# A change to a kernel

A Trainium2 kernel in raw Bass. Each change is traced through the code before it is run; then its result is given, and at the end why.

## The inputs

From the reference program:

~~~python
D_MODEL = 1024
BATCH = 1
SEQ = 1024
DEPTH = 1
DEC_BATCH = 8
DEC_SEQ = 4
PAST_LEN = 256
PAGE_SIZE = 128
MIX_WIDTH = D_MODEL
M_HEADS = 4
M_HEAD_DIM = MIX_WIDTH // 2 // M_HEADS
M_WIDTH = M_HEADS * M_HEAD_DIM
M_CHUNK = 64
A_HEADS = 8
A_HEAD_DIM = (MIX_WIDTH - M_WIDTH) // A_HEADS
A_WIDTH = A_HEADS * A_HEAD_DIM
IDX_HEADS = 8
IDX_DIM = 64
TOPK_MAX = 256
Q_BLOCK = 128
ROPE_THETA = 500000.0
ROT_FRACTION = 4
D_FF = -(-8 * D_MODEL // (3 * 256)) * 256
ALPHA = (2 * DEPTH) ** 0.25
BETA = (8 * DEPTH) ** -0.25
LN_EPS = 1e-5
IN_SPLITS = (M_WIDTH, M_WIDTH, M_WIDTH, M_WIDTH, M_HEADS, M_HEADS,
             A_WIDTH, A_WIDTH, A_WIDTH,
             IDX_HEADS * IDX_DIM, IDX_DIM, IDX_HEADS)
IN_DIM = sum(IN_SPLITS)
kernel_name = "hymba_mlstm_dsa_deepnorm_step"
_drawn_inputs = setup_inputs
def setup_inputs(seed: int = 0) -> dict:
    key = jax.random.key(seed)
    ks = jax.random.split(key, 24)
    n_pages = PAST_LEN // PAGE_SIZE
    n_used = DEC_BATCH * n_pages
    n_pool = n_used + n_used // 4
    nrm = lambda k, shape, scale: jax.random.normal(k, shape, jnp.float32) * scale
    f_bias = jnp.linspace(3.0, 6.0, M_HEADS, dtype=jnp.float32)
    b_gate = jnp.concatenate([nrm(ks[10], (DEPTH, M_HEADS), 0.1),
                              f_bias[None, :] + nrm(ks[11], (DEPTH, M_HEADS), 0.1)], axis=-1)
    return {
        "x_prompt": nrm(ks[0], (BATCH, SEQ, D_MODEL), 1.0),
        "x_sample": nrm(ks[1], (DEC_BATCH, DEC_SEQ, D_MODEL), 1.0),
        "cache_k": nrm(ks[2], (DEPTH, n_pool, PAGE_SIZE, A_HEADS, A_HEAD_DIM), 1.0),
        "cache_v": nrm(ks[3], (DEPTH, n_pool, PAGE_SIZE, A_HEADS, A_HEAD_DIM), 1.0),
        "cache_kidx": nrm(ks[4], (DEPTH, n_pool, PAGE_SIZE, IDX_DIM), 1.0),
        "state_C": nrm(ks[5], (DEPTH, DEC_BATCH, M_HEADS, M_HEAD_DIM, M_HEAD_DIM), 0.1),
        "state_n": nrm(ks[6], (DEPTH, DEC_BATCH, M_HEADS, M_HEAD_DIM), 0.1),
        "state_m": nrm(ks[7], (DEPTH, DEC_BATCH, M_HEADS), 1.0),
        "page_table": jax.random.permutation(ks[8], n_pool)[:n_used].reshape(DEC_BATCH, n_pages).astype(jnp.int32),
        "w_in": nrm(ks[9], (DEPTH, D_MODEL, IN_DIM), D_MODEL ** -0.5),
        "b_gate": b_gate,
        "w_out": nrm(ks[12], (DEPTH, MIX_WIDTH, D_MODEL), MIX_WIDTH ** -0.5 * BETA),
        "ln1_g": 1.0 + nrm(ks[13], (DEPTH, D_MODEL), 0.05),
        "ln1_b": nrm(ks[14], (DEPTH, D_MODEL), 0.02),
        "w_gate": nrm(ks[15], (DEPTH, D_MODEL, D_FF), D_MODEL ** -0.5),
        "w_up": nrm(ks[16], (DEPTH, D_MODEL, D_FF), D_MODEL ** -0.5),
        "w_down": nrm(ks[17], (DEPTH, D_FF, D_MODEL), D_FF ** -0.5 * BETA),
        "ln2_g": 1.0 + nrm(ks[18], (DEPTH, D_MODEL), 0.05),
        "ln2_b": nrm(ks[19], (DEPTH, D_MODEL), 0.02),
    }
def setup_inputs(seed=0):
    import zlib
    import numpy as np
    out = dict(_drawn_inputs(seed))
    spreads = {}
    factors = {'ln1_b': 2.748, 'ln2_b': 2.846}
    for name, (base, spread) in spreads.items():
        noise = np.random.default_rng([zlib.crc32(name.encode()), seed]).standard_normal(out[name].shape)
        drawn = base * np.exp(spread * noise) if base else spread * noise
        out[name] = __import__('jax').numpy.asarray(drawn.astype(out[name].dtype))
    for name, factor in factors.items():
        out[name] = (out[name] * factor).astype(out[name].dtype)
    return out
~~~

## The kernel

This version passes the check below. Parts that the changes do not touch are left out, as marked.

~~~python
import concourse.bass as bass
from concourse import mybir
from contextlib import ExitStack
F32 = mybir.dt.float32
F32R = mybir.dt.float32r
I32 = mybir.dt.int32
ALU = mybir.AluOpType
ACT = mybir.ActivationFunctionType
P = 128
D = 1024
KD = D // P
SEQ = 1024
NB, NT = 8, 4
SMP = NB * NT
T = SEQ + SMP
TILES = SEQ // P + 1
# ... lines 17 to 26 left out
MF = FF // P
# ... lines 28 to 34 left out
RING = 6
# ... lines 36 to 38 left out
def rows(i):
    return SMP if i == LAST else P
def build(nc, x_prompt, x_sample, cache_k, cache_v, cache_kidx, state_C, state_n, state_m, page_table,
# ... lines 42 to 47 left out
    with ctx:
        def sem(name):
            return ctx.enter_context(nc.semaphore(name))
# ... lines 51 to 110 left out
        wsplit = [put(f"w_split{u}", at, 2 * KD * HALF, F32R).rearrange("p (s k n) -> p s k n", s=2, k=KD)
                  for u, at in enumerate((mixT_at, mkT_at))]
        wraw = [put(f"w_unit{u}", at, KD * HALF).rearrange("p (k n) -> p k n", k=KD)
                for u, at in enumerate((kT_at + 2048, iqT_at))]
# ... lines 115 to 128 left out
        PS = [ctx.enter_context(nc.psum_tensor(f"bank{i}", [P, 512], F32)) for i in range(8)]
        square_in = sem("square_in")
        const_in = sem("const_in")
        x_in = [sem(f"x_in{s}") for s in range(3)]
        x_low = sem("x_low")
# ... lines 134 to 137 left out
        wcol_in = sem("wcol_in")
        filled, freed = sem("filled"), sem("freed")
        roped, rope_step = sem("roped"), sem("rope_step")
        stored = [sem(f"stored{s}") for s in range(STG)]
        scored = sem("scored")
        causal_done = sem("causal_done")
        topk_step, topk_turn = sem("topk_step"), sem("topk_turn")
        zeroed = sem("zeroed")
        wsel_done = sem("wsel_done")
        masks_done = sem("masks_done")
        big = ["iq", "ak", "aq", "av", "mv", "mk", "mq", "mo"]
# ... lines 149 to 155 stand in the diff
                out.append(("tm", g, u, i))
# ... lines 157 to 163 stand in the diff
        jobs += [("kxT", q) for q in range(4)] + [("idxd", g) for g in range(2)] + [("scd",)]
        for g in ("ak", "aq", "av", "mv"):
            jobs += tm_jobs(g, 0, g in ("ak", "aq")) + tm_jobs(g, 1, g in ("ak", "aq"))
        jobs += [("gate", w, c) for w in range(2) for c in range(3)]
        for g in ("mk", "mq", "mo"):
            jobs += [("fm", g, m, c) for m in range(4) for c in range(3)]
        pos = {job: n for n, job in enumerate(jobs)}
        fm_no = {job: n for n, job in enumerate(j for j in jobs if j[0] == "fm")}
        unit_end = {}
        for n, j in enumerate(jobs):
            if j[0] == "tm" and j[1] != "ik":
# ... lines 175 to 177 left out
        staged = [j for j in jobs if j[0] == "tm"]
        stage_no = {j: s for s, j in enumerate(staged)}
        rope_jobs = [j for j in staged if j[1] in ("iq", "ik", "ak", "aq")]
        rope_no = {j: r for r, j in enumerate(rope_jobs)}
# ... lines 182 to 186 left out
        idx_jobs = [j for j in jobs if j[0] == "idx"]
        idx_no = {j: r for r, j in enumerate(idx_jobs)}
        turned_into = dict(iq=iqT, ik=kiT, ak=kT, aq=qT)
        def tile_cols(i):
            return slice(i * P, i * P + rows(i))
# ... lines 192 to 212 left out
        for n, (i, h) in enumerate(steps2):
# ... lines 214 to 243 left out
        for n, (i, h) in enumerate(steps2):
            turned_before[n + 1] = turned_before[n] + 1 + (widths[i] > 512)
        def pe_attention(pe):
            pe.wait_ge(freed, len(jobs))
            def scores(n):
                i, h = steps2[n]
                lo = 64 * (h % 2)
                if n >= 2:
                    pe.wait_ge(att_masked, steps_before(n))
                for c in range(-(-widths[i] // 512)):
                    wd = min(512, widths[i] - 512 * c)
                    mm = pe.matmul(scores_bank(n, c)[:, 0:wd], qT[lo:lo + 64, h // 2, tile_cols(i)],
                                   kT[lo:lo + 64, h // 2, 512 * c:512 * c + wd], start=True, stop=True)
# ... lines 257 to 300 left out
        def dve_attention(dve):
# ... lines 302 to 309 left out
            for what, n in schedule:
                if what == "scores":
# ... lines 312 to 317 left out
                    for c in range(nc_):
                        wd = min(512, widths[i] - 512 * c)
                        dve.tensor_tensor_reduce(weights_slot(n)[:, 512 * c:512 * c + wd], scores_bank(n, c)[:, 0:wd],
                                                 mask_of(i)[:, 512 * c:512 * c + wd], 1.0, -3e38, ALU.add, ALU.max,
                                                 m8[:, c:c + 1]).then_inc(neg_step, 1)
                    base = sum(-(-widths[a] // 512) + 1 for a, _ in steps2[:n])
# ... lines 324 to 376 left out
        def sp_attention(sp):
            sp.wait_ge(filled, len(jobs))
            for i in range(TILES):
                r = rows(i)
# ... lines 381 to 385 left out
            for i in range(TILES):
                sp.dma_start(mv_tm[0:rows(i), i, :], mv_dram[i * P:i * P + rows(i), :]).then_inc(mv_loaded, 16)
            for n, dst in enumerate((mkT, mixT[:, 0:4, :], moT)):
# ... lines 389 to 481 left out
        def dve_samples(dve):
            for g in range(2):
# ... lines 484 to 494 left out
                for h in range(AH):
                    lo = 64 * (h % 2)
                    src = PS[6 + g][lo:lo + 64, :].rearrange("p (b q n) -> p b q n", b=4, q=4)
                    c = dve.tensor_copy(qT[lo:lo + 64, h // 2, SEQ + 16 * g:SEQ + 16 * g + 16]
# ... lines 499 to 508 left out
        for word in (kT_at, work0):
            sets.append([put(f"spread_{word}_{r}", word + r * T, T) for r in range(3)])
# ... lines 511 to 574 left out
        def dve_rows(dve):
            dve.wait_ge(freed, pos["gate", 1, 2] + 1)
# ... lines 577 to 586 left out
            dve.tensor_tensor_scan(b_row, not_first, lf, 0.0, ALU.mult, ALU.add)
            dve.tensor_tensor_scan(m_row[:, 0:SEQ], lf[:, 0:SEQ], ig[:, 0:SEQ], 0.0, ALU.add, ALU.max)\
                .then_inc(row_step, 1)
            dve.wait_ge(m_in, 16)
            for b in range(NB):
                c = slice(SEQ + NT * b, SEQ + NT * b + NT)
                dve.tensor_tensor_scan(m_row[:, c], lf[:, c], ig[:, c], m_prev[0:MH, LAST + b:LAST + b + 1],
                                       ALU.add, ALU.max).then_inc(row_step, 1)
            step = 3 + NB
            dve.wait_ge(row_step, step)
# ... lines 597 to 599 left out
            dve.wait_ge(row_step, step + 1)
            dve.tensor_tensor(b_row, b_row, m_row, ALU.subtract).then_inc(row_step, 1)
            dve.wait_ge(row_step, step + 2)
            dve.tensor_tensor(g_row[:, 0:SEQ].rearrange("h (c t) -> h c t", t=P),
                              b_row[:, 0:SEQ].rearrange("h (c t) -> h c t", t=P),
                              m_prev[0:MH, 0:LAST].unsqueeze(2).to_broadcast([MH, LAST, P]), ALU.add)
            dve.tensor_tensor(g_row[:, SEQ:T].rearrange("h (c t) -> h c t", t=NT),
                              b_row[:, SEQ:T].rearrange("h (c t) -> h c t", t=NT),
                              m_prev[0:MH, LAST:LAST + NB].unsqueeze(2).to_broadcast([MH, NB, NT]), ALU.add)\
# ... lines 609 to 619 left out
        def pe_columns(pe):
# ... lines 621 to 626 left out
            for c in range(CK):
                pe.transpose(PS[3][0:rows(c), c * MH:(c + 1) * MH], a_row[:, tile_cols(c)], ident[0:MH, 0:MH])
# ... lines 629 to 631 left out
        def pe_mlstm(pe):
# ... lines 633 to 639 left out
            def scores(h, s):
# ... lines 641 to 644 left out
                for i, c in enumerate(range(4 * s, min(4 * s + 4, CK))):
                    r = rows(c)
# ... lines 647 to 731 left out
        def act_mlstm(act):
# ... lines 733 to 742 left out
            def weights(h):
                wt = sets[h % 2][0]
                act.wait_ge(wt_arg, h + 1)
                for c in range(CK):
                    r = rows(c)
# ... lines 748 to 828 left out
        def dve_mlstm(dve):
            def argument(h):
                wt = sets[h % 2][0]
                dve.wait_ge(bc_freed, 9 * h + 3)
                dve.tensor_tensor(wt[:, 0:SEQ].rearrange("p (c t) -> p c t", t=P),
                                  wt[:, 0:SEQ].rearrange("p (c t) -> p c t", t=P),
                                  causal_t.unsqueeze(1).to_broadcast([P, LAST, P]), ALU.add)
                dve.tensor_tensor(wt[0:SMP, SEQ:T], wt[0:SMP, SEQ:T], new_mask_t, ALU.add).then_inc(wt_arg, 1)
# ... lines 837 to 845 left out
            def carry(h, s):
                gb = sets[h % 2][1]
                for i in range(2):
# ... lines 849 to 851 left out
                    if s < 2:
                        for e in range(2):
# ... lines 854 to 859 left out
                            else:
                                dve.wait_ge(cs_step, LAST * h + c)
                                u = dve.scalar_tensor_tensor(
                                    out=state[:, c, :], in0=state[:, c - 1, :], scalar=gb[:, (c + 1) * P - 1:(c + 1) * P],
                                    in1=bank[:, 2 * e * P:(2 * e + 2) * P], op0=ALU.mult, op1=ALU.add)
# ... lines 865 to 867 left out
                    else:
                        for b in range(4):
                            t = SEQ + NT * (4 * i + b) + NT - 1
                            x = c_smp[:, h % 2, 4 * i + b, :]
                            u = dve.scalar_tensor_tensor(out=x, in0=x, scalar=gb[:, t:t + 1],
                                                         in1=bank[:, b * P:(b + 1) * P], op0=ALU.mult, op1=ALU.add)
                    u.then_inc(cs_done, 1)
            def denominator(h, s):
# ... lines 876 to 885 left out
                if s == 2:
# ... lines 887 to 891 left out
                    dve.tensor_tensor(n_h, n_h, PS[7][:, P:P + NB], ALU.add).then_inc(n_final, 1)
# ... lines 893 to 928 left out
        gain, bias_ = (put(f"norm_{n}", HS0 + 4 * T + r * D, D) for r, n in enumerate(("gain", "bias")))
        wds = ws.rearrange("p (s k n) -> p s k n", s=2, k=2)
        norms = {}
        for name in ("first", "second"):
            norms[name] = {s: sem(f"{name}_{s}") for s in
                           ("gb_in", "stat", "var_in", "std", "shift", "centred", "gained", "normed", "nT", "nput")}
# ... lines 935 to 942 left out
        d_ps, d_added = sem("d_ps"), sem("d_added")
# ... lines 944 to 946 left out
        MD = D // P
        GROUPS = MF // 2
        def sp_out(sp):
# ... lines 950 to 957 left out
            with sp.Fori(1, MD // 2) as j:
                load(j)
        def sp_x_back(sp):
            sp.wait_ge(mix_lo, KD)
            for i in range(TILES):
                src = x_prompt[0, i * P:(i + 1) * P, :] if i < LAST else x_sample.rearrange("b t d -> (b t) d")
                sp.dma_start(x_tm[0:rows(i), i, :], src).then_inc(x_back, 16)
# ... lines 965 to 967 left out
        def pe_out(pe):
            pe.sem_inc(y_ps, 6)
            pe.sem_inc(turned, 6)
# ... lines 971 to 982 left out
            def turn(j, u):
                pe.wait_ge(y_put, j * 6 + (6 + 3 * u + 3))
                for g in range(3):
                    pe.wait_ge(added, j * 6 + (3 * u + g + 1))
                    for i in range(4 * g, min(4 * g + 4, TILES)):
                        mm = pe.transpose(PS[6 + (3 * u + g) % 2][0:rows(i), (i % 4) * P:(i % 4 + 1) * P],
# ... lines 989 to 991 left out
            with pe.Fori(0, MD // 2 - 1) as j:
# ... lines 993 to 996 left out
            product(MD // 2 - 1, 1)
            turn(MD // 2 - 1, 0)
            turn(MD // 2 - 1, 1)
        def act_out(act):
            act.sem_inc(y_put, 6)
# ... lines 1002 to 1017 left out
            with act.Fori(0, MD // 2 - 1) as j:
# ... lines 1019 to 1022 left out
            high(MD // 2 - 1, 1)
            empty(MD // 2 - 1, 0)
            empty(MD // 2 - 1, 1)
        def dve_out(dve):
            dve.sem_inc(added, 2)
            dve.sem_inc(o_lo, 2)
# ... lines 1029 to 1031 left out
            def add(j, u):
                for g in range(3):
# ... lines 1034 to 1041 left out
                    dve.scalar_tensor_tensor(out=x, in0=x, scalar=float(ALPHA), in1=y, op0=ALU.mult, op1=ALU.add)\
                        .then_inc(added, 1)
            def stat(j, u):
                for g in range(3):
                    dve.wait_ge(added, j * 6 + (2 + 3 * u + g + 1))
                    for i in range(4 * g, min(4 * g + 4, TILES)):
                        s = dve.bn_stats(stats[0:rows(i), i, bass.ds(j * 12 + 6 * u, 6)],
                                         x_tm[0:rows(i), i, bass.ds(j * (2 * P) + u * P, P)])
# ... lines 1050 to 1058 left out
            with dve.Fori(0, MD // 2 - 1) as j:
                add(j, 0)
                low(j + 1, 0)
                stat(j, 0)
                add(j, 1)
                low(j + 1, 1)
                stat(j, 1)
            add(MD // 2 - 1, 0)
            stat(MD // 2 - 1, 0)
            add(MD // 2 - 1, 1)
            stat(MD // 2 - 1, 1)
        NEEDS = [-(-(c + 1) * CH // P) for c in range(3)]
        def dve_x1(dve):
# ... lines 1072 to 1074 left out
            dve.wait_ge(col_stat, MD)
            for i in range(TILES):
                r = rows(i)
# ... lines 1078 to 1080 left out
            dve.tensor_scalar(rstd, moments[:, :, 1], float(EPS), None, ALU.add).then_inc(nm["var_in"], 1)
# ... lines 1082 to 1084 left out
            for i in range(TILES + 2):
                if i < TILES:
                    r = rows(i)
# ... lines 1088 to 1090 left out
                if i >= 2:
                    for g in range(2):
# ... lines 1093 to 1095 left out
                        hi, lo = (xs[:, s, 4 * g:4 * g + 4, tile_cols(i - 2)] for s in range(2))
                        dve.tensor_copy(hi, x).then_inc(x1_hi, 1)
                        dve.wait_ge(x1_hi, n + 1)
                        dve.tensor_tensor(lo, x, hi.bitcast(F32), ALU.subtract).then_inc(x1_lo, 1)
# ... lines 1100 to 1102 left out
        def pe_x1(pe, n):
            nm = norms["first"]
            i, g = divmod(n, 2)
            r = rows(i)
# ... lines 1107 to 1113 left out
        def act_x1(act):
            nm = norms["first"]
            act.wait_ge(nm["gb_in"], 32)
            for n in range(2 * TILES):
                i, g = divmod(n, 2)
                act.wait_ge(nm["nT"], n + 1)
                for k in range(4):
                    m = 4 * g + k
                    a = act.activation(y_acc[:, m, tile_cols(i)], PS[6 + n % 2][:, k * P:k * P + rows(i)], ACT.Identity,
                                       bias=bias_col[:, m:m + 1], scale=gain_col[:, m:m + 1])
                a.then_inc(nm["nput"], 1)
        def sp_ffn(sp):
# ... lines 1126 to 1134 left out
            with sp.Fori(0, GROUPS - 1) as g:
# ... lines 1136 to 1139 left out
            gate(GROUPS - 1, 1)
            sp.wait_ge(wd_lo, GROUPS)
            sp.dma_start(wdraw, wd[:, 2 * (GROUPS - 1):2 * GROUPS, :]).then_inc(wd_in, 16)
        def pe_down(pe, g, s, n, d, c):
            pe.wait_ge(d_added, g * (3 * MD) + (n + 1))
            for k in range(2):
                for a, b in PARTS:
                    mm = pe.matmul(PS[6 + n % 2][:, 0:CH], wds[:, a, k, d * P:(d + 1) * P],
                                   hs[:, 2 * s + k, b, c * CH:(c + 1) * CH],
                                   start=(k == 0 and (a, b) == PARTS[0]), stop=(k == 1 and (a, b) == PARTS[-1]))
            mm.then_inc(d_ps, 1)
        def dve_add(dve, g, n, d, c):
            y = y_acc[:, d, c * CH:(c + 1) * CH]
            dve.wait_ge(d_ps, g * (3 * MD) + (3 * MD + n + 1))
            dve.tensor_tensor(y, y, PS[6 + n % 2][:, 0:CH], ALU.add).then_inc(d_added, 1)
        def pe_ffn(pe):
# ... lines 1156 to 1175 left out
            def down(g, s):
                pe.wait_ge(wd_lo, g + 2)
                pe.wait_ge(h_lo2, g * 6 + 6)
                for d in range(MD):
                    for c in range(3):
                        pe_down(pe, g, s, 3 * d + c, d, c)
# ... lines 1182 to 1187 left out
            with pe.Fori(0, (GROUPS - 3) // 2) as j:
                body(j * 2 + 1, 1)
                body(j * 2 + 2, 0)
            body(GROUPS - 2, 1)
            body(GROUPS - 1, 0)
# ... lines 1193 to 1196 left out
        def act_ffn(act):
# ... lines 1198 to 1203 left out
            def high_down(g):
                act.wait_ge(wd_in, g * 16 + 16)
                act.wait_ge(d_ps, g * (3 * MD) + 3 * MD)
# ... lines 1207 to 1214 left out
            with act.Fori(0, GROUPS - 1) as g:
                body(g)
            body(GROUPS - 1, True)
        def dve_ffn(dve):
# ... lines 1219 to 1231 left out
            def add(g):
                for d in range(MD):
                    for c in range(3):
                        dve_add(dve, g, 3 * d + c, d, c)
            def body(g, s):
                hide(g, 0, s)
                add(g - 1)
# ... lines 1239 to 1244 left out
            with dve.Fori(0, (GROUPS - 3) // 2) as j:
                body(j * 2 + 1, 1)
                body(j * 2 + 2, 0)
            body(GROUPS - 2, 1)
            body(GROUPS - 1, 0)
        def pool_ffn(pool):
# ... lines 1251 to 1253 left out
            def low_down(g):
                pool.wait_ge(wd_hi, g + 1)
                pool.tensor_tensor(wds[:, 1], wdraw, wds[:, 0].bitcast(F32), ALU.subtract).then_inc(wd_lo, 1)
            pool.sem_inc(g_lo, 1)
            pool.sem_inc(wd_lo, 1)
            low(0, 0)
            with pool.Fori(0, GROUPS - 1) as g:
                low(g, 1)
                low(g + 1, 0)
                low_down(g)
            low(GROUPS - 1, 1)
# ... lines 1265 to 1277 stand in the diff
                        pe.wait_ge(nm["nput"], n - 3)
                    for k in range(4):
                        mm = pe.transpose(PS[n % 4][0:rows(i), k * P:(k + 1) * P], y_acc[:, 4 * g + k, tile_cols(i)], ident)
# ... lines 1281 to 1287 stand in the diff
        def act_y(act):
            nm = norms["second"]
            def centre(tiles):
                act.wait_ge(nm["shift"], tiles.stop)
                for i in tiles:
                    r = rows(i)
                    act.activation(y_tm[0:r, i, :], y_tm[0:r, i, :], ACT.Identity, bias=moments[0:r, i, 0:1],
                                   scale=rstd[0:r, i:i + 1]).then_inc(nm["centred"], 1)
            for c in range(3):
                for n in range(2 * BATCHES[c].start, 2 * BATCHES[c].stop):
                    i, g = divmod(n, 2)
                    act.wait_ge(nm["nT"], n + 1)
                    act.activation(y_tm[0:rows(i), i, 512 * g:512 * g + 512], PS[n % 4][0:rows(i), :], ACT.Copy)\
# ... lines 1301 to 1305 left out
        def dve_y(dve):
            nm = norms["second"]
            step = 0
            dve.memset(moments, 1.0).then_inc(nm["stat"], 1)
            def stat(c):
                nonlocal step
                for i in BATCHES[c]:
                    r = rows(i)
# ... lines 1314 to 1317 left out
                step += 2 if step == 0 else 1
                dve.wait_ge(nm["stat"], step)
                for i in BATCHES[c]:
                    r = rows(i)
                    s = dve.bn_aggr(moments[0:r, i, :], stats[0:r, i, 0:12])
                s.then_inc(nm["stat"], 1)
                step += 1
                dve.wait_ge(nm["stat"], step)
                t = slice(BATCHES[c].start, BATCHES[c].stop)
                dve.tensor_scalar(rstd[:, t], moments[:, t, 1], float(EPS), None, ALU.add).then_inc(nm["var_in"], 1)
                dve.wait_ge(nm["std"], c + 1)
                dve.reciprocal(rstd[:, t], rstd[:, t]).then_inc(nm["stat"], 1)
                step += 1
                dve.wait_ge(nm["stat"], step)
                for i in BATCHES[c]:
                    dve.scalar_tensor_tensor(out=moments[:, i, 0:1], in0=moments[:, i, 0:1], scalar=-1.0,
                                             in1=rstd[:, i:i + 1], op0=ALU.mult, op1=ALU.mult).then_inc(nm["shift"], 1)
            def scale(c):
                dve.wait_ge(nm["gb_in"], 32)
                for i in BATCHES[c]:
# ... lines 1338 to 1346 stand in the diff
                    scale(c - 1)
            stat(2)
# ... lines 1349 to 1355 stand in the diff
        def sp_phase5(sp):
            sp_out(sp)
            sp_ffn(sp)
            nm = norms["second"]
            sp.wait_ge(d_ps, 3 * MD * GROUPS)
# ... lines 1361 to 1367 stand in the diff
        def pe_phase5(pe):
            pe.wait_ge(gated, MH)
            pe.sem_inc(gu_ps, 6)
            pe.sem_inc(d_ps, 3 * MD)
            pe_out(pe)
            pe_ffn(pe)
            pe_y(pe)
        def act_phase5(act):
            act_out(act)
            high(act, 0, 0)
            act_std(act, norms["first"])
# ... lines 1379 to 1384 left out
        def dve_phase5(dve):
            dve.sem_inc(h_made, 3)
            dve.sem_inc(d_added, 2)
# ... lines 1388 to 1424 left out
        def _(sp):
            sp.dma_start(sq, c_square).then_inc(square_in, 16)
            def load_x(i):
                if i >= 3:
                    sp.wait_ge(filled, pos["xT", i - 3, 1] + 1)
                src = x_prompt[0, i * P:(i + 1) * P, :] if i < LAST else x_sample.rearrange("b t d -> (b t) d")
                sp.dma_start(xin[0:rows(i), i % 3, :], src).then_inc(x_in[i % 3], 16)
            win = w_in[0].rearrange("(k p) n -> p k n", p=P)
            def load_w(n):
                g, u = units[n]
                if n:
                    sp.wait_ge(w_lo, n)
                if n == 4:
                    sp.wait_ge(filled, pos["scd",] + 1)
                sp.dma_start(wraw[n >= 4], win[:, :, col[g] + HALF * u:col[g] + HALF * (u + 1)]).then_inc(w_in_s, 16)
            for i in range(3):
                load_x(i)
            load_w(0)
            for i in range(3, TILES):
                load_x(i)
            sp.dma_start(rope, c_rope).then_inc(const_in, 16)
            sp.dma_start(small, c_small).then_inc(const_in, 16)
            sp.dma_start(crow[0:MH, :], c_rows).then_inc(const_in, 16)
            sp.dma_start(ptab[:, :], page_table.rearrange("(a b) n -> a (b n)", a=1)).then_inc(const_in, 16)
            sp.dma_start(gate_b[0:MH, :], b_gate[0, :].rearrange("(w h) -> h w", w=2),
                         allow_slow_non_contiguous=True).then_inc(const_in, 16)
            sp.dma_start(wsm[:, :, 0:NSM], win[:, :, IK:IK + NSM]).then_inc(wsm_in, 16)
            sp.dma_start(wsm[:, :, NSM:80], win[:, :, MI:MI + 8]).then_inc(wsm_in, 16)
            load_w(1)
            load_w(2)
            sp.wait_ge(const_in, 16 * 5)
            with sp.Fori(0, NB * PAGES) as j:
                page = sp.value_load(ptab[0:1, bass.ds(j, 1)], min_val=0, max_val=cache_kidx.shape[1] - 1)
                for twin in range(2):
                    sp.dma_start(kix_flat[:, bass.ds(j * P + twin * IDX_D, IDX_D)],
                                 cache_kidx[0, bass.ds(page, 1)].rearrange("a p n -> (a p) n")).then_inc(kix_in, 16)
            def store(g, u, i):
                j = ("tm", g, u, i)
                s = stage_no[j] % STG
                if g in ("ak", "ik"):
                    sp.wait_ge(roped, rope_no[j] + 1)
                else:
                    sp.wait_ge(freed, pos[j] + 1)
                smp, prm = dict(ak=(k_sample, k_prompt), av=(v_sample, v_prompt), ik=(kidx_sample, kidx_prompt),
                                mv=(None, None))[g]
                if g == "mv":
                    dst = mv_dram[i * P:i * P + rows(i), :]
# ... lines 1472 to 1481 left out
                sp.dma_start(dst, stage[0:rows(i), s, 0:w]).then_inc(stored[s], 16)
# ... lines 1483 to 1493 left out
            for n in range(2, len(units)):
# ... lines 1495 to 1499 left out
                elif g != "aq":
                    for m in range(2 * u, 2 * u + 2):
                        for c in range(3):
                            f = fm_no["fm", g, m, c]
                            sp.wait_ge(freed, pos["fm", g, m, c] + 1)
                            sp.dma_start(fm_dram[("mk", "mq", "mo").index(g), m, :, c * CH:(c + 1) * CH],
                                         fstage[:, f % FST, :]).then_inc(fstored[f % FST], 16)
            for s in range(STG):
                sp.wait_ge(stored[s], 16 * seen[s])
            for s in range(FST):
                sp.wait_ge(fstored[s], 16 * (len(fm_no) // FST))
            sp_rest(sp)
        @block.tensor
        def _(pe):
            pe.wait_ge(square_in, 16)
            for n, job in enumerate(jobs):
                kind = job[0]
# ... lines 1517 to 1524 stand in the diff
                    if j == 0:
                        pe.wait_ge(x_in[i % 3], 16 * (i // 3 + 1))
                    for k in range(4):
                        mm = pe.transpose(bank[:, k * P:k * P + r], xin[0:r, i % 3, (4 * j + k) * P:(4 * j + k + 1) * P],
                                          ident[0:r, 0:r])
                elif kind == "tm":
                    _, g, u, i = job
                    if g == "ik":
                        pe.wait_ge(freed, pos["ikf", 2] + 1)
                        mm = pe.transpose(bank[0:rows(i), 0:NSM], kiT[0:NSM, tile_cols(i)], ident[0:NSM, 0:NSM])
                    else:
                        pe.wait_ge(w_lo, unit_no[g, u] + 1)
                        w = wsplit[unit_no[g, u] % 2]
                        pe.wait_ge(x_low, 2 * i + 2)
                        for k in range(KD):
                            for a, b in PARTS:
                                mm = pe.matmul(bank[0:rows(i), 0:HALF], xs1[:, a, k, tile_cols(i)], w[:, b, k, :],
                                               start=(k == 0 and (a, b) == PARTS[0]),
                                               stop=(k == KD - 1 and (a, b) == PARTS[-1]))
                elif kind == "ikf":
                    _, c = job
# ... lines 1546 to 1551 left out
                elif kind == "tr":
                    _, g, u, i = job
                    r = rows(i)
                    pe.wait_ge(roped, rope_no["tm", g, u, i] + 1)
                    s = stage_no["tm", g, u, i] % STG
                    for k in range(1 if g == "ik" else 2):
                        mm = pe.transpose(bank[:, k * P:k * P + r], stage[0:r, s, k * P:(k + 1) * P], ident[0:r, 0:r])
                elif kind == "idx":
                    _, i, h, c = job
                    wd = min(512, widths[i] - 512 * c)
                    if h == 0 and c == 0:
                        pe.wait_ge(freed, pos["tr", "ik", 0, i] + 1)
                    lo = 64 * (h % 2)
                    mm = pe.matmul(bank[:, 0:wd], iqT[lo:lo + 64, h // 2, tile_cols(i)],
                                   kiT[lo:lo + 64, 512 * c:512 * c + wd], start=True, stop=True)
                elif kind == "kxT":
                    _, q = job
# ... lines 1569 to 1572 left out
                elif kind == "idxd":
                    _, g = job
                    pe.wait_ge(freed, pos["kxT", 3] + 1)
# ... lines 1576 to 1585 left out
                elif kind == "scd":
                    pe.wait_ge(freed, pos["idxd", 1] + 1)
# ... lines 1588 to 1590 left out
                elif kind == "fm":
                    _, g, m, c = job
# ... lines 1593 to 1600 left out
                elif kind == "gate":
                    _, w, c = job
                    for k in range(KD):
                        for a, b in PARTS:
                            mm = pe.matmul(bank[0:MH, 0:CH], wgate_s[:, a, k, 4 * w:4 * w + 4],
                                           xs1[:, b, k, c * CH:(c + 1) * CH],
                                           start=(k == 0 and (a, b) == PARTS[0]),
                                           stop=(k == KD - 1 and (a, b) == PARTS[-1]))
                mm.then_inc(filled, 1)
            pe_rest(pe)
        @block.scalar
        def _(act):
            def high(n):
                act.wait_ge(w_in_s, 16 * (n + 1))
# ... lines 1615 to 1621 stand in the diff
                for unit in high_before.get(n, ()):
                    high(unit)
                    if unit == 1:
                        act.wait_ge(wsm_in, 32)
                        act.activation(wsm_s[:, 0], wsm[:, :, 0:NSM], ACT.Copy).then_inc(wsm_hi, 1)
                        act.activation(wgate_s[:, 0], wsm[:, :, NSM:80], ACT.Copy).then_inc(wsm_hi, 1)
                kind = job[0]
                bank = PS[n % RING]
                if kind == "tm":
                    _, g, u, i = job
                    s = stage_no[job]
                    if s >= STG:
                        last = staged[s - STG]
                        if last[1] in ("iq", "ik", "ak", "aq"):
                            act.wait_ge(filled, pos[("tr",) + last[1:]] + 1)
# ... lines 1637 to 1641 left out
                if kind == "xT":
                    _, i, j = job
                    out = act.activation(xs1[:, 0, 4 * j:4 * j + 4, tile_cols(i)],
                                         bank[:, :].rearrange("p (k n) -> p k n", k=4)[:, :, 0:rows(i)], ACT.Copy)
                elif kind == "tm":
                    _, g, u, i = job
                    r, st = rows(i), stage[:, stage_no[job] % STG, :]
# ... lines 1649 to 1655 left out
                elif kind == "ikf":
                    _, c = job
                    out = act.activation(kiT[0:NSM, c * CH:(c + 1) * CH], bank[0:NSM, 0:CH], ACT.Copy)
                elif kind == "tr":
                    _, g, u, i = job
                    r = rows(i)
                    if g == "ik":
                        out = act.activation(kiT[:, tile_cols(i)], bank[:, 0:r], ACT.Copy)
                    else:
                        if g == "ak":
                            act.wait_ge(w_lo, 4)
                        if g == "aq" and i == 0:
                            act.wait_ge(filled, pos["idxd", 1] + 1)
                        if i == LAST and g in ("iq", "aq"):
                            act.wait_ge(zeroed, 1)
                            for h in range(4 * u, 4 * u + 4):
                                lo, k = 64 * (h % 2), h // 2 - 2 * u
                                act.activation(
                                    qbd[lo:lo + 64, h // 2, :, NT * h:NT * h + NT],
                                    bank[lo:lo + 64, k * P:k * P + SMP].rearrange("p (b t) -> p b t", b=NB), ACT.Copy)
                        out = act.activation(turned_into[g][:, 2 * u:2 * u + 2, tile_cols(i)],
                                             bank[:, 0:HALF].rearrange("p (k n) -> p k n", k=2)[:, :, 0:r], ACT.Copy)
                elif kind == "idx":
                    _, i, h, c = job
                    wd = min(512, widths[i] - 512 * c)
                    out = act.activation(relu[:, idx_no[job] % 4, 0:wd], bank[:, 0:wd], ACT.Relu)
                elif kind == "kxT":
                    _, q = job
# ... lines 1684 to 1691 left out
                elif kind == "fm":
                    _, g, m, c = job
# ... lines 1694 to 1696 left out
                    out = act.activation(fstage[:, f % FST, :], bank[:, 0:CH],
                                         ACT.Sigmoid if g == "mo" else ACT.Copy,
                                         scale=float(P ** -0.5) if g == "mk" else 1.0)
                elif kind == "gate":
                    _, w, c = job
                    if w == 0 and c == 0:
                        act.wait_ge(const_in, 16 * 5)
                    out = act.activation(gates[0:MH, w, c * CH:(c + 1) * CH], bank[0:MH, 0:CH], ACT.Identity,
                                         bias=gate_b[0:MH, w:w + 1])
                out.then_inc(freed, 1)
            act_rest(act)
        @block.gpsimd
        def _(pool):
            pool.memset(qbd, 0.0).then_inc(zeroed, 1)
            pool.wait_ge(const_in, 16 * 5)
            steps = 0
            def rope_tile(job):
                nonlocal steps
                _, g, u, i = job
                r, hn = rows(i), 2 if g == "ik" else AH // 2
                s = stage[0:r, stage_no[job] % STG, 0:hn * AD].rearrange("p (h n) -> p h n", h=hn)
                t = ropet[0:r, 0:hn * 32].rearrange("p (h n) -> p h n", h=hn)
                cos = rope[0:r, i, 0, :].unsqueeze(1).to_broadcast([r, hn, 16])
                sin = rope[0:r, i, 1, :].unsqueeze(1).to_broadcast([r, hn, 16])
                pool.wait_ge(freed, pos[job] + 1)
                if steps:
                    pool.wait_ge(roped, steps)
                pool.tensor_tensor(t[:, :, 0:16], s[:, :, 0:16], cos, ALU.mult)
                pool.tensor_tensor(t[:, :, 16:24], s[:, :, 8:16], sin[:, :, 0:8], ALU.mult)
                pool.tensor_tensor(t[:, :, 24:32], s[:, :, 0:8], sin[:, :, 8:16], ALU.mult).then_inc(rope_step, 1)
                pool.wait_ge(rope_step, steps + 1)
                pool.tensor_tensor(s[:, :, 0:16], t[:, :, 0:16], t[:, :, 16:32], ALU.add).then_inc(roped, 1)
                steps += 1
            def low(n):
                pool.wait_ge(w_hi, n + 1)
# ... lines 1732 to 1742 stand in the diff
                if job == ("tm", "ik", 0, LAST):
                    pool.wait_ge(wcol_in, 16 * (NB + 1))
                    for g in range(2):
                        pool.tensor_scalar(wsel[:, g, :], wsel_mask[:, g, :], wcol[:, g:g + 1], None, ALU.mult)\
                            .then_inc(wsel_done, 1)
            for n in range(unit_no["aq", 1] + 3, len(units)):
                low(n)
            pool_rest(pool)
        @block.vector
# ... lines 1752 to 1760 stand in the diff
            for job in idx_jobs:
                _, i, h, c = job
                r = idx_no[job]
                wd = min(512, widths[i] - 512 * c)
                cols = slice(512 * c, 512 * c + wd)
                dve.wait_ge(freed, pos[job] + 1)
                src = relu[:, r % 4, 0:wd]
                w = iw[:, i, h:h + 1]
                if h == 0:
                    dve.tensor_scalar(score[i][:, cols], src, w, None, ALU.mult).then_inc(scored, 1)
                else:
                    dve.wait_ge(scored, idx_no["idx", i, h - 1, c] + 1)
                    dve.scalar_tensor_tensor(out=score[i][:, cols], in0=src, scalar=w, in1=score[i][:, cols],
                                             op0=ALU.mult, op1=ALU.add).then_inc(scored, 1)
                if h == AH - 1 and 512 * c + wd == widths[i]:
                    dve.wait_ge(scored, r + 1)
                    diag = score[i][:, widths[i] - P:widths[i]]
                    dve.tensor_tensor(diag, diag, causal, ALU.add).then_inc(causal_done, 1)
            dve.wait_ge(causal_done, n_sparse)
            dve.wait_ge(freed, pos["scd",] + 1)
            sd, m8d = scd[0:SMP, :], m8[0:SMP, 24:32]
            dve.tensor_tensor(sd[:, PAST:SC_W], sd[:, PAST:SC_W], new_mask, ALU.add).then_inc(topk_step, 1)
            dve.wait_ge(topk_step, 1)
            step = 1
            def rounds(count, streams):
                nonlocal step
                n = len(streams)
                with dve.Fori(0, count) as rnd:
                    for best, row in streams:
                        dve.max(best, row).then_inc(topk_step, 1)
                    for u, (best, row) in enumerate(streams):
                        dve.wait_ge(topk_step, rnd * (2 * n) + (step + 1 + u))
                        dve.sem_inc(topk_turn, 1)
                        dve.match_replace(row, best, row, TAKEN).then_inc(topk_step, 1)
                    dve.wait_ge(topk_step, rnd * (2 * n) + (step + 2 * n))
                step += 2 * n * count
            for a in range(FIRST_SPARSE, TILES - 1, 3):
                streams = [(m8[:, 8 * u:8 * u + 8], score[a + u]) for u in range(3)]
                with_samples = TOPK_S // 8 if a == FIRST_SPARSE else 0
                if with_samples:
                    rounds(with_samples, streams + [(m8d, sd)])
                rounds(TOPK // 8 - with_samples, streams)
            for i in range(FIRST_SPARSE, TILES - 1):
                dve.tensor_scalar(score[i], score[i], -2e38, NEG, ALU.is_gt, ALU.mult).then_inc(masks_done, 1)
            one_more = m8[0:SMP, 0:8]
            dve.memset(one_more, TAKEN).then_inc(topk_step, 1)
            step += 1
            dve.max(m8d, sd).then_inc(topk_step, 1)
            dve.wait_ge(topk_step, step + 1)
            dve.tensor_copy(one_more[:, 0:1], m8d[:, 0:1]).then_inc(topk_step, 1)
            dve.wait_ge(topk_step, step + 2)
            dve.match_replace(sd, one_more, sd, TAKEN).then_inc(topk_step, 1)
            dve.wait_ge(topk_step, step + 3)
            dve.tensor_scalar(sd, sd, -2e38, NEG, ALU.is_gt, ALU.mult).then_inc(masks_done, 1)
            dve_rest(dve)
_INS = ['x_prompt', 'x_sample', 'cache_k', 'cache_v', 'cache_kidx', 'state_C', 'state_n', 'state_m', 'page_table',
# ... lines 1817 to 1821 left out
def shape_constants():
# ... lines 1823 to 1834 left out
    pos = np.zeros((TILES, P), f)
    pos[:LAST] = np.arange(SEQ).reshape(LAST, P)
    pos[LAST] = PAST + r % NT
    inv = f(500000.0) ** (-(np.arange(half, dtype=f) / f(half)))
    ang = pos[:, :, None] * inv
# ... lines 1840 to 1852 left out
def kernel(**inputs):
# ... lines 1854 to 1860 left out
    given += [(f"shape_constant_{n}", _np.ascontiguousarray(a)) for n, a in enumerate(shape_constants())]
# ... lines 1862 to 1864 left out
    for i, shape in enumerate(_OUTS):
        args.append(nc.dram_tensor(f"out_{i}_dram", shape, F32, kind="ExternalOutput").ap())
    for i, shape in enumerate(_SCRATCH):
# ... lines 1868 to 1871 left out
~~~

## The check

Each version is built for the chip and then run in the instruction-level simulator with its race detector on. The run must end, and the outputs must be finite and agree with the reference within bounds. A version can fail by a data race, a semaphore race, a deadlock, NaN or inf, wrong values, a read of memory that it has not written, or a refusal by the build. The simulator fills memory that was never written with NaN and refuses most reads of bytes that still belong to an earlier tile.

## Change 1, to the kernel above

~~~diff
--- before.py
+++ after.py
@@ -149,7 +149,6 @@
         col = dict(iq=IQ, ak=AK, aq=AQ, av=AV, mv=MV, mk=MK, mq=MQ, mo=MO)
         units = [(g, u) for g in big for u in range(2)]
         unit_no = {unit: n for n, unit in enumerate(units)}
-        jobs = [("xT", i, j) for i in range(TILES) for j in range(2)]
         def tm_jobs(g, u, turned):
             out = []
             for i in range(TILES):
@@ -157,7 +156,13 @@
                 if turned and i >= 2:
                     out.append(("tr", g, u, i - 2))
             return out + ([("tr", g, u, TILES - 2), ("tr", g, u, TILES - 1)] if turned else [])
-        jobs += tm_jobs("iq", 0, True) + tm_jobs("iq", 1, True)
+        jobs, first_unit = [], tm_jobs("iq", 0, True)
+        for i in range(TILES):
+            jobs += [("xT", i, 0), ("xT", i, 1)]
+            if i >= 2:
+                jobs += first_unit[:2]
+                first_unit = first_unit[2:]
+        jobs += first_unit + tm_jobs("iq", 1, True)
         jobs += [("ikf", c) for c in range(3)] + tm_jobs("ik", 0, True)
         for i in range(FIRST_SPARSE, TILES - 1):
             jobs += [("idx", i, h, c) for h in range(AH) for c in range(-(-widths[i] // 512))]
@@ -1265,13 +1270,15 @@
             low_down(GROUPS - 1)
         DONE = [(c + 1) * CH // P for c in range(2)] + [TILES]
         BATCHES = [range(DONE[c - 1] if c else 0, DONE[c]) for c in range(3)]
-        FIRST_D = GROUPS - 1
+        LAST_GROUP = GROUPS - 1
+        BY_DVE = range(TILES - 2, TILES)
+        dve_normed = sem("dve_normed")
         def pe_y(pe):
             nm = norms["second"]
             pe.wait_ge(wd_lo, GROUPS + 1)
             pe.wait_ge(h_lo2, 6 * GROUPS)
             def turn(c):
-                pe.wait_ge(d_added, 3 * MD * FIRST_D + (2 + MD * (c + 1)))
+                pe.wait_ge(d_added, 3 * MD * LAST_GROUP + (2 + MD * (c + 1)))
                 for n in range(2 * BATCHES[c].start, 2 * BATCHES[c].stop):
                     i, g = divmod(n, 2)
                     if n >= 4:
@@ -1281,7 +1288,7 @@
                     mm.then_inc(nm["nT"], 1)
             for c in range(3):
                 for d in range(MD):
-                    pe_down(pe, FIRST_D, 0, MD * c + d, d, c)
+                    pe_down(pe, LAST_GROUP, 0, MD * c + d, d, c)
                     if d == 2 and c:
                         turn(c - 1)
             turn(2)
@@ -1338,9 +1345,12 @@
                     y = y_tm[0:rows(i), i, :]
                     dve.wait_ge(nm["centred"], i + 1)
                     dve.tensor_tensor(y, y, gain[0:rows(i), :], ALU.mult).then_inc(nm["gained"], 1)
+                    if i in BY_DVE:
+                        dve.wait_ge(nm["gained"], i + 1)
+                        dve.tensor_tensor(y, y, bias_[0:rows(i), :], ALU.add).then_inc(dve_normed, 1)
             for c in range(3):
                 for d in range(MD):
-                    dve_add(dve, FIRST_D, MD * c + d, d, c)
+                    dve_add(dve, LAST_GROUP, MD * c + d, d, c)
                     if d == 4 and c:
                         stat(c - 1)
                 if c:
@@ -1349,7 +1359,7 @@
             scale(2)
         def pool_y(pool):
             nm = norms["second"]
-            for i in range(TILES):
+            for i in range(BY_DVE.start):
                 pool.wait_ge(nm["gained"], i + 1)
                 y = y_tm[0:rows(i), i, :]
                 pool.tensor_tensor(y, y, bias_[0:rows(i), :], ALU.add).then_inc(nm["normed"], 1)
@@ -1361,7 +1371,10 @@
             sp.dma_start(gain, ln2_g[0].partition_broadcast(P)).then_inc(nm["gb_in"], 16)
             sp.dma_start(bias_, ln2_b[0].partition_broadcast(P)).then_inc(nm["gb_in"], 16)
             for i in range(TILES):
-                sp.wait_ge(nm["normed"], i + 1)
+                if i in BY_DVE:
+                    sp.wait_ge(dve_normed, i - BY_DVE.start + 1)
+                else:
+                    sp.wait_ge(nm["normed"], i + 1)
                 dst = y_prompt[0, i * P:(i + 1) * P, :] if i < LAST else y_sample.rearrange("b t d -> (b t) d")
                 sp.dma_start(dst, y_tm[0:rows(i), i, :]).then_inc(y_stored, 16)
             sp.wait_ge(y_stored, 16 * TILES)
@@ -1517,8 +1530,9 @@
                 bank = PS[n % RING]
                 if n >= RING:
                     pe.wait_ge(freed, n - RING + 1)
-                    if n - RING < 2 * TILES:
-                        pe.wait_ge(x_low, n - RING + 1)
+                    if jobs[n - RING][0] == "xT":
+                        _, i, j = jobs[n - RING]
+                        pe.wait_ge(x_low, 2 * i + j + 1)
                 if kind == "xT":
                     _, i, j = job
                     r = rows(i)
@@ -1615,7 +1629,7 @@
                 if n >= 2:
                     act.wait_ge(filled, unit_end[n - 2] + 1)
                 act.activation(wsplit[n % 2][:, 0], wraw[n >= 4], ACT.Copy).then_inc(w_hi, 1)
-            high_before = {6: [0], 2 * TILES: [1]}
+            high_before = {6: [0], pos["tm", "iq", 0, 6]: [1]}
             for n in range(2, len(units)):
                 high_before.setdefault(unit_end[n - 2] + 1, []).append(n)
             for n, job in enumerate(jobs):
@@ -1732,11 +1746,13 @@
                 hi, lo = wsplit[n % 2][:, 0], wsplit[n % 2][:, 1]
                 pool.tensor_tensor(lo, wraw[n >= 4], hi.bitcast(F32), ALU.subtract).then_inc(w_lo, 1)
             low(0)
+            for i in range(6):
+                rope_tile(("tm", "iq", 0, i))
             low(1)
             for part, (w, ws_) in enumerate(((wsm[:, :, 0:NSM], wsm_s), (wsm[:, :, NSM:80], wgate_s))):
                 pool.wait_ge(wsm_hi, part + 1)
                 pool.tensor_tensor(ws_[:, 1], w, ws_[:, 0].bitcast(F32), ALU.subtract).then_inc(wsm_lo, 1)
-            for job in rope_jobs:
+            for job in rope_jobs[6:]:
                 rope_tile(job)
                 if job[3] == LAST and job[1] != "ik":
                     low(unit_no[job[1], job[2]] + 2)
@@ -1752,9 +1768,10 @@
         def _(dve):
             for n in range(2 * TILES):
                 i, j = divmod(n, 2)
-                dve.wait_ge(freed, n + 1)
+                job_no = pos["xT", i, j]
+                dve.wait_ge(freed, job_no + 1)
                 hi, lo = (xs1[:, s, 4 * j:4 * j + 4, tile_cols(i)] for s in range(2))
-                dve.tensor_tensor(lo, PS[n % RING][:, :].rearrange("p (k n) -> p k n", k=4)[:, :, 0:rows(i)],
+                dve.tensor_tensor(lo, PS[job_no % RING][:, :].rearrange("p (k n) -> p k n", k=4)[:, :, 0:rows(i)],
                                   hi.bitcast(F32), ALU.subtract).then_inc(x_low, 1)
             dve.wait_ge(square_in, 16)
             dve.wait_ge(const_in, 16 * 5)
~~~

### Trace

1. The hunks in order.
 - Job list: `("xT", i, j)` entries are interleaved with `tm_jobs("iq", 0, True)`. This alters `jobs`, `pos` and the `n % RING` bank of some early jobs.
 - `FIRST_D` becomes `LAST_GROUP`, and `BY_DVE` and the semaphore `dve_normed` are added.
 - `pe_y` and the `dve_add` call take the rename.
 - `scale` adds the bias on Vector for tiles 7 and 8.
 - `pool_y` stops at tile 6.
 - `sp_phase5` waits on `dve_normed` for tiles 7 and 8.
 - The Tensor bank-reuse wait on `x_low` is re-indexed.
 - `high_before` moves unit 1 to before `pos["tm", "iq", 0, 6]`.
 - Pool runs six `rope_tile` calls between `low(0)` and `low(1)`.
 - Vector's `x_low` loop uses `pos["xT", i, j]`.

2. New order, by hand. With TILES = 9, `first_unit` is tm0, tm1, tm2, tr0, tm3, tr1, tm4, tr2, tm5, tr3, tm6, tr4, tm7, tr5, tm8, tr6, tr7, tr8, which is 18 entries. Positions:
 - xT0 at 0,1; xT1 at 2,3; xT2 at 4,5; tm0 at 6, tm1 at 7.
 - xT3 at 8,9; tm2 at 10, tr0 at 11.
 - xT4 at 12,13; tm3 at 14, tr1 at 15.
 - xT5 at 16,17; tm4 at 18, tr2 at 19.
 - xT6 at 20,21; tm5 at 22, tr3 at 23.
 - xT7 at 24,25; tm6 at 26, tr4 at 27.
 - xT8 at 28,29; tm7 at 30, tr5 at 31.
 - The rest are tm8 at 32, tr6 to tr8 at 33 to 35, and iq unit 1 from 36.

 The old list had all eighteen xT jobs at 0 to 17, ahead of any tm.

3. Bank reuse on Tensor. Job 6 takes bank 0, last used by job 0 (xT 0,0). It waits for `freed` 1 and `x_low` 2*0+0+1 = 1. Job 10 takes bank 4 after job 4 (xT 2,0) and waits for `x_low` 5. Job 12 follows job 6, a tm, so `freed` alone is asked. Vector waits for `freed` at `job_no + 1`, and reads `PS[job_no % RING]`. For n = 6, `job_no` is 8 and the bank is 2, which is where Tensor wrote xT(3,0). The indices agree on both sides.

4. What feeds the first tm? Tensor at job 6 runs `pe.wait_ge(w_lo, unit_no[g, u] + 1)`, which is `w_lo` ≥ 1, and `pe.wait_ge(x_low, 2 * i + 2)`, which is 2. The second is met by Vector. `w_lo` is raised by Pool in `low(0)`, which waits for `w_hi` ≥ 1. Scalar raises `w_hi` in `high(0)`, still placed before job 6, after `load_w(0)`. SP issues `load_w(0)` after three `load_x` calls that carry no wait, so `w_hi` reaches 1.

5. Does Pool reach `low(0)`? Its stream begins `pool.memset(qbd, 0.0).then_inc(zeroed, 1)`, then `pool.wait_ge(const_in, 16 * 5)`, and the call to `low(0)` comes after the two helper definitions. So `low(0)` needs `const_in` = 80. The five increments of 16 are in the SP stream: `rope`, `small`, `crow`, `ptab` and `gate_b`. That is exactly 5 × 16 = 80, so every one of them is needed.

6. When does SP issue these five? They follow `for i in range(3, TILES): load_x(i)`. Inside, `sp.wait_ge(filled, pos["xT", i - 3, 1] + 1)` stops SP itself before each copy is issued. Values under the new `pos`:
 - load_x(3): pos 1, so `filled` ≥ 2.
 - load_x(4): pos 3, so `filled` ≥ 4.
 - load_x(5): pos 5, so `filled` ≥ 6. These three are met by jobs 0 to 5, which are xT only.
 - load_x(6): pos["xT", 3, 1] = 9, so `filled` ≥ 10.
 - load_x(7): `filled` ≥ 14. load_x(8): `filled` ≥ 18.

 Under the old order load_x(6) needed 8 and load_x(8) needed 12, all xT jobs, so Pool had no part in them.

7. Can `filled` reach 10 before the constants come? `filled` gets one increment per job, and Tensor works the list in order. Ten increments require jobs 0 to 9, hence tm0 at position 6. Job 6 is held at `w_lo` ≥ 1, so `filled` stays at 6. The ring is:
 - SP at load_x(6) waits for `filled` 10.
 - Tensor at job 6 waits for `w_lo` 1.
 - Pool waits for `const_in` 80.
 - `const_in` waits for SP to get past load_x(6), (7) and (8).

 No member can move. The Trainium skill's overview says each engine has its own instruction stream and synchronizes only through semaphores, so no other path releases the ring.

8. Could another increment break it? The printed increment of `w_lo` before this point is only that in `low`; the `pool.sem_inc(wd_lo, 1)` in `pool_ffn` is another semaphore. Some lines before the SP body are left out, but the wait for 80 matches the five visible DMAs exactly, and nothing printed adds a sixth. The diff does not touch the SP preamble, so the constants were not moved ahead of the loads.

9. Would there be a second stall behind it? tr0 at 11 waits for `roped` 1 from Pool, whose `rope_tile` reads `rope`, another of the constants. load_x(7) needs `filled` 14, past tr0, so the same dependence would recur even if `w_lo` arrived earlier.

10. The rest of the early work: high(1) before job 26 waits for `w_in_s` 32, which follows `load_w(1)` in SP after all loads. `unit_no` is 1, so `load_w(1)` asks for `w_lo` 1. Scalar evacuates tm0 to tm5 (up to 22) before it. Pool's six rope calls match tiles 0 to 5 before `low(1)`. tr4 at 27 needs `roped` 5, which these six calls provide. This order is consistent in itself, and lies past the stall. Stage reuse for these tiles depends on `STG`, which is left out.

11. Tail change. For tile 7 Vector waits for `gained` 8, its own completed multiply, and then adds `bias_` in SBUF, legal for Vector. `gb_in` ≥ 32 was waited for at the top of `scale`. `dve_normed` reaches 1 then 2; SP waits for 1 at tile 7 and 2 at tile 8. Pool's `normed` reaches 7 for tiles 0 to 6, and SP asks for at most 7 there. `LAST_GROUP` equals the former `FIRST_D`. Nothing fails here in the printed lines.

12. Does any fault come before the stall? Before it run only xT jobs 0 to 5, their evacuations, Vector's subtracts and `high(0)`. Banks 0 to 5 are all fresh, and `wsplit[0]` is written only by `high(0)`. No race appears there. The forecast is a deadlock, certain on every schedule: SP, Tensor and Pool wait on each other, with Scalar held at `filled` 7 and Vector at `freed` 9.

Verdict before the run: it deadlocks (chance of passing: 3 in 100).

### Result

The version deadlocked.

~~~text
DeadlockException: Deadlock detected!
simulate(): machine quiescent with 29 timeline(s) still parked — deadlock:
  core 0 I-10311: parked on SemWait { wait: SyncWait { sync_type: semaphore, id: 120, ant_name: Some("filled"), wait_mode: sem_ge_imm, wait_value: Some(7), wait_reg: None }, receive_overhead_ns: 8 }
  core 0 I-1117: parked on SemWait { wait: SyncWait { sync_type: semaphore, id: 108, ant_name: Some("w_lo"), wait_mode: sem_ge_imm, wait_value: Some(1), wait_reg: None }, receive_overhead_ns: 12 }
  core 0 I-12258: parked on SemWait { wait: SyncWait { sync_type: semaphore, id: 101, ant_name: Some("const_in"), wait_mode: sem_ge_imm, wait_value: Some(80), wait_reg: None }, receive_overhead_ns: 8 }
[cut]
~~~

## Trying a fix

Step 7 found this ring. `const_in` 80 parks Pool, `w_lo` 1 parks Tensor at job 6, and `filled` 7 parks Scalar; SP's entry is cut. The five constant copies must be issued before `load_x(6)`, which waits for `filled` 10; moving them keeps the new job order.

~~~diff
--- before.py
+++ after.py
@@ -1454,6 +1454,4 @@
                 load_x(i)
             load_w(0)
-            for i in range(3, TILES):
-                load_x(i)
             sp.dma_start(rope, c_rope).then_inc(const_in, 16)
             sp.dma_start(small, c_small).then_inc(const_in, 16)
@@ -1462,4 +1460,6 @@
             sp.dma_start(gate_b[0:MH, :], b_gate[0, :].rearrange("(w h) -> h w", w=2),
                          allow_slow_non_contiguous=True).then_inc(const_in, 16)
+            for i in range(3, TILES):
+                load_x(i)
             sp.dma_start(wsm[:, :, 0:NSM], win[:, :, IK:IK + NSM]).then_inc(wsm_in, 16)
             sp.dma_start(wsm[:, :, NSM:80], win[:, :, MI:MI + 8]).then_inc(wsm_in, 16)
~~~

The constant copies now follow three `load_x` calls and `load_w(0)`, none of which waits, so Pool reaches `low(0)` and the rope calls. `load_x(8)` needs `filled` 18, and `load_w(1)` precedes `high(1)` at job 26. The remaining risk is placement: `high(1)` and the page loads may now precede the last xT jobs, and the addresses of `xin` and the page buffer are left out. A pass is likely. Chance of passing: 80 in 100.

The patched version passed the check.

The run confirms that issuing the copies ahead of `load_x(3)` opens the ring, and that the feared overlap of `xin` or page buffers, a guess about left-out addresses, raises no error here; it was not run on a chip. This cures the fault and adds no wait. `load_x(3)` to `load_x(8)` now queue behind five copies. The try's "must be issued before `load_x(6)`" holds only while Pool's wait stands before `low(0)`.

## Why change 1 failed

The deciding rule is in the code: a copy behind a wait on its queue is not issued until that wait is met. Before the change all eighteen `xT` jobs came first, so `load_x(8)` asked for jobs in which Pool had no part.

Moving Pool's wait behind `low(0)` alone would open this ring but leave a second: `tr0` needs a rope call, and `load_x(7)` waits past it (not run). A chip would hang too; the Trainium skill's page on hangs lists unsatisfiable semaphore waits as a cause.

The trace in hindsight. The forecast was right. Steps 5 to 7 decided it and hold. The "only" in step 12 passes over Pool's `pool.memset(qbd, 0.0)` and SP's first copies, which also run before the stall and do not change the forecast. Scalar's wait in step 12 rested on left-out lines; the message bears it out. Vector's wait for `freed` 9 is not in the printed part of the message. Step 9's second dependence is real in the code and absent from the patched version, whose constants precede every load that waits. Step 10 left `STG` open; the patched version's pass settles it for the simulator. That version keeps step 11's tail as the change wrote it and passes with it.

To carry over. When a job list shared by several engines is reordered, recompute every `pos`-based wait on the load queue, and check that no copy queued behind it is needed by the awaited job or by work that now comes before it.
